# A change to a kernel

A Trainium2 kernel in Tile for eight cores. Each change is traced through the code before it is run; then its result is given, and at the end why.

## The inputs

From the reference program:

~~~python
D_MODEL = 1024
BATCH = 1
SEQ = 2048
DEPTH = 2
GRID_W = 64
CTX_LEN = 256
EPS = 1e-6
POOL_GROUPS = 4
POOL_WINDOWS = (2, 4, 8, 16)
POOL_WIDTH = D_MODEL // 4
POOL_GROUP_DIM = POOL_WIDTH // POOL_GROUPS
HEAD_DIM = 128
N_Q_HEADS = (D_MODEL - POOL_WIDTH) // HEAD_DIM
N_KV_HEADS = 2
ATT_WIDTH = N_Q_HEADS * HEAD_DIM
KV_WIDTH = N_KV_HEADS * HEAD_DIM
Q_BLOCK = 128
ROPE_THETA = 10000.0
ROPE_FREQS = HEAD_DIM // 4
EVEN_SPLITS = (POOL_WIDTH, 2 * POOL_WIDTH, 2 * POOL_WIDTH + ATT_WIDTH,
               2 * POOL_WIDTH + ATT_WIDTH + KV_WIDTH, 2 * POOL_WIDTH + ATT_WIDTH + 2 * KV_WIDTH)
EVEN_IN = 2 * POOL_WIDTH + 2 * ATT_WIDTH + 2 * KV_WIDTH
EVEN_MIX = POOL_WIDTH + ATT_WIDTH
HY_ORDER = 2
HY_WIDTH = 3 * D_MODEL // 4
HY_EMB = 33
HY_BANDS = (HY_EMB - 1) // 2
HY_HIDDEN = 64
HY_DECAY_TARGET = 1e-2
HY_FAST_DECAY = 0.3
HY_SLOW_DECAY = 1.5
FN_WIDTH = D_MODEL - HY_WIDTH
ODD_IN = (HY_ORDER + 2) * HY_WIDTH + 2 * FN_WIDTH
ODD_MIX = HY_WIDTH + FN_WIDTH
~~~

## The kernel

This version passes the check below. Parts that the changes do not touch are left out, as marked.

~~~python
import math
import numpy as np
import ml_dtypes
import concourse.bass as bass
import concourse.tile as tile
from concourse import mybir
BF = mybir.dt.bfloat16
FH = mybir.dt.float16
F32 = mybir.dt.float32
ALU = mybir.AluOpType
ACTF = mybir.ActivationFunctionType
AX = mybir.AxisListType
RG = [list(range(8))]
ALLAX = ("core_a", "core_b", "hbm")
NBF = ml_dtypes.bfloat16
DBG = None
def input_shard_spec():
    return {
        "x": (None, ALLAX, None),
        "ctx": (None, ALLAX, None),
        "w_mod": (None, None, ALLAX),
        "b_mod": (None, ALLAX),
    }
def _rope_consts():
    inv = 10000.0 ** (-np.arange(32, dtype=np.float64) / 32)
    t = np.arange(2048)
    row, col = t // 64, t % 64
    ang = np.stack([row[:, None] * inv, col[:, None] * inv], 1)
    cos = np.repeat(np.cos(ang)[:, :, None, :], 2, 2).reshape(2048, 128)
    sin = np.repeat(np.sin(ang)[:, :, None, :], 2, 2).reshape(2048, 128)
    cs = np.zeros((8, 128, 2, 288), np.float32)
    for r in range(8):
        cs[r, :, 0, :256] = cos[r * 256:(r + 1) * 256].T
        cs[r, :, 1, :256] = sin[r * 256:(r + 1) * 256].T
        cs[r, :, 0, 256:] = 1.0
    rot = np.zeros((128, 128), np.float32)
    for a in range(2):
        for f in range(32):
            i0, i1 = a * 64 + f, a * 64 + 32 + f
            rot[i1, i0] = -1.0
            rot[i0, i1] = 1.0
    return cs, rot
def _pool_consts():
    b = np.zeros((8, 128, 4, 3, 256), np.float32)
    for r in range(8):
        for g, w in enumerate((2, 4, 8, 16)):
            for j in range(256):
                t = r * 256 + j
                lo, hi = max(0, t - w // 2), min(2048, t + w // 2)
                c = 1.0 / (hi - lo)
                for s in range(lo, hi):
                    l = s - r * 256
                    v = c - (1.0 if s == t else 0.0)
                    if 0 <= l < 256:
                        b[r, l % 128, g, l // 128, j] += v
                    else:
                        rr, off = s // 256, s % 256
                        e = off if off < 8 else 8 + (off - 248)
                        b[r, rr * 16 + e, g, 2, j] += v
    return b.reshape(8, 128, 4 * 3 * 256)
def _edge_sel():
    s = np.zeros((8, 8, 4), np.float32)
    m = np.ones((8, 128, 2), np.float32)
    for r in range(8):
        if r > 0:
            s[r, r - 1, 0] = 1.0
        else:
            m[r, :, 0] = 0.0
        if r < 7:
            s[r, r + 1, 3] = 1.0
        else:
            m[r, :, 1] = 0.0
    return s, m
def _fft_consts():
    a16 = np.arange(16)
    a32 = np.arange(32)
    def stage_a(na):
        a = np.arange(na)
        w = np.zeros((na, 32))
        for r in range(32):
            f1 = r if r <= 16 else r - 16
            ph = 2 * np.pi * a * f1 / 32
            w[:, r] = np.cos(ph) if r <= 16 else -np.sin(ph)
        return w
    fa16 = np.zeros((8, 16, 8, 32))
# ... lines 86 to 99 left out
    for r in range(32):
        f1 = r if r <= 16 else r - 16
        ph = 2 * np.pi * a16 * f1 / 32
        if r == 0 or r == 16:
            v = np.cos(ph)
        elif r < 16:
            v = 2 * np.cos(ph)
        else:
            v = -2 * np.sin(ph)
        for c in range(4):
            wi[c, r, c, :] = v / 4096
    ga = np.zeros((16, 16))
    for r in range(16):
        f1 = r if r <= 8 else r - 8
        ph = 2 * np.pi * a16 * f1 / 16
        ga[:, r] = np.cos(ph) if r <= 8 else -np.sin(ph)
    fg = np.zeros((8, 16, 8, 16))
    for c in range(8):
        fg[c, :, c, :] = ga
    gb = np.zeros((128, 16, 3, 128))
    for f1 in range(16):
        th = 2 * np.pi * ((b[:, None] * (f1 + 16 * f2[None, :])) % 2048) / 2048
        gb[:, f1, 0] = np.cos(th)
        gb[:, f1, 1] = -np.sin(th)
        gb[:, f1, 2] = np.sin(th) if f1 <= 8 else -np.cos(th)
    return (fa16.reshape(128, 256), fa32.reshape(128, 128), fb.reshape(128, -1), ib.reshape(128, -1),
            wi.reshape(128, 64), fg.reshape(128, 128), gb.reshape(128, -1))
def _filter_consts():
    L = 2048
# ... lines 129 to 148 left out
def _fn_cs():
    k = np.arange(256)
    th = 2 * np.pi * (np.outer(k, k) % 256) / 256
    n = 1.0 / math.sqrt(2048.0 * 256.0)
    return np.stack([np.cos(th) * n, np.sin(th) * n], 1).reshape(256, 512)
def kernel(tc, ins, outs):
    nc = tc.nc
    dbg = DBG
    def inl(name, arr, dt=NBF):
        return nc.inline_tensor(np.ascontiguousarray(np.asarray(arr).astype(dt)), name=name)
    pid = nc.partition_id()
    cs_np, rot_np = _rope_consts()
    fa16, fa32, fb, ib, wi, fg, gb = _fft_consts()
# ... lines 162 to 176 left out
    evn = [0]
    from contextlib import ExitStack
    with ExitStack() as st:
        st.enter_context(nc.allow_low_precision("bf16 intermediates"))
        st.enter_context(nc.allow_non_contiguous_dma(reason="small parameter loads"))
        cp = st.enter_context(tc.sbuf_pool(name="const", bufs=1))
        wk = st.enter_context(tc.sbuf_pool(name="work", bufs=2))
        dp = st.enter_context(tc.tile_pool(name="dram", bufs=1, space=bass.MemoryType.DRAM))
        pp = st.enter_context(tc.psum_pool(name="psum", bufs=1))
        def ps(shape, dt=F32, tag="s", name="ps"):
            bufs = {"s": 5, "t": 2, "o": 1}[tag]
            return pp.tile(shape, dt, tag=tag, name=name, bufs=bufs)
        def T(shape, dt=BF, name="t", tag=None, pool=None, **kw):
            return (pool or cp).tile(shape, dt, name=name, tag=tag or name, **kw)
        def RING(shape, name, dt=BF):
            return cp.tile(shape, dt, name=name, tag="ring", bufs=4)
        def BIG(shape, name, dt=BF):
            return cp.tile(shape, dt, name=name, tag="big6", bufs=4)
        def evac(out_ap, in_ap):
            evn[0] += 1
            if evn[0] % 2:
                nc.scalar.copy(out_ap, in_ap)
            else:
                nc.vector.tensor_copy(out_ap, in_ap)
        def dump(name, ap):
            if dbg is not None and name in dbg:
                shape = list(ap.shape)
                d = nc.dram_tensor("dbg_" + name, shape, ap.dtype)
                nc.sync.dma_start(out=d[tuple(slice(None) for _ in shape)], in_=ap)
        man = ExitStack()
        man.enter_context(tc.manual_schedule(engines={mybir.EngineType.PE, mybir.EngineType.Activation, mybir.EngineType.DVE, mybir.EngineType.Pool, mybir.EngineType.SP}))
        sync = nc.sync
        cc_raw = T([128, 2, 8], name="cc_raw")
        bm = T([1, 2, 384], name="bm")
        nc.scalar.dma_start(out=cc_raw[:, 0, :], in_=ins["c"][0, :].rearrange("(p k) -> p k", k=8))
        nc.scalar.dma_start(out=cc_raw[:, 1, :], in_=ins["c_ctx"][:].rearrange("(p k) -> p k", k=8))
        wm = RING([128, 2, 8, 384], "wm")
        sync.dma_start(out=wm[:, 0, :, :], in_=ins["w_mod"][0, :, :].rearrange("(p k) n -> p k n", k=8))
        sync.dma_start(out=bm[:], in_=ins["b_mod"][:, :].unsqueeze(0))
        emb = wk.tile([33, 2, 2, 256], BF, name="emb", tag="sqj")
        sync.dma_start(out=emb[:].rearrange("p a b c -> p (a b c)"), in_=d_emb[bass.ds(pid, 1), :, :].rearrange("o p f -> (o p) f"))
        w1s = T([33, 64], name="w1s")
        w2s = T([128, 64], name="w2s")
# ... lines 220 to 232 left out
        for a, nm in enumerate(("hy_freq", "hy_b1", "hy_b2")):
            for i in range(2):
                nc.gpsimd.dma_start(out=rows[92 + a:93 + a, 64 * i:64 * (i + 1)], in_=ins[nm][0:1, :])
        sync.dma_start(out=rows[16:70, :], in_=ins["hy_conv_w"][0, :, :].rearrange("t (j p) -> (t j) p", p=128))
        sync.dma_start(out=rows[70:88, :], in_=ins["hy_conv_b"][0, :].rearrange("(j p) -> j p", p=128))
        sync.dma_start(out=rows[88:90, :], in_=ins["pool_scale"][0, :].rearrange("(j p) -> j p", p=128))
        FA16, FA32, WI, FG, ID, rot = sm[:, 0:256], sm[:, 256:384], sm[:, 384:448], sm[:, 448:576], sm[:, 576:704], sm[:, 704:832]
        w0v = ins["ev_w_in"][0, :, :].rearrange("(k p) n -> p k n", p=128)
        Wkv = RING([128, 8, 768], "Wkv")
        sync.dma_start(out=Wkv[:, :, 0:256], in_=w0v[:, :, 1280:1536])
        ones_b = T([128, 128], name="ones_b")
# ... lines 244 to 251 left out
        def rpow(out_ap, ss_ap, inv_n, post=1.0):
            p, n = ss_ap.shape
            tmp = wk.tile([128, 16], F32, name="rpt")
            nc.vector.tensor_scalar(tmp[:p, :n], ss_ap, inv_n / (post * post), 1e-6 / (post * post), op0=ALU.mult, op1=ALU.add)
            nc.gpsimd.tensor_tensor(out_ap, tmp[:p, :n], nhalf[:p, :n], op=ALU.pow)
        cth = wk.tile([128, 2, 8], F32, name="cth")
        nc.scalar.activation(cth[:], cc_raw[:], ACTF.Tanh, scale=0.5)
        cth2 = wk.tile([128, 2, 8], F32, name="cth2")
        nc.vector.tensor_scalar(cth2[:], cth[:], 0.5, 0.5, op0=ALU.mult, op1=ALU.add)
        cc = T([128, 8, 2], name="cc")
        nc.vector.tensor_tensor(cc[:].rearrange("p k s -> p s k"), cth2[:], cc_raw[:], op=ALU.mult)
        modp = T([128, 2, 2, 8, 2], F32, name="modp")
        gateb = T([128, 2, 1024], FH, name="gateb")
        m_alls = [None, None]
        def modulate_mm(l):
            m_loc = T([2, 384], FH, name="m_loc%d" % l)
            pm = ps([2, 384], tag="t")
            for k in range(8):
                nc.tensor.matmul(pm[:], cc[:, k, :], wm[:, l, k, :], start=(k == 0), stop=False)
            nc.tensor.matmul(pm[:], ones_b[0:1, 0:2], bm[0:1, l, :], start=False, stop=True)
            nc.vector.tensor_copy(m_loc[:], pm[:])
            return m_loc
        def modulate_x(l, m_loc):
            m_all = T([2, 8, 384], FH, name="m_all%d" % l, tag=("bigB", "hkT")[l])
            m_alls[l] = m_all
            with tc.collective(replica_groups=RG, shared_outs=[m_all[:]], sems=1) as c_:
                inc = c_.remote_dma_broadcast_einops(m_all[:], m_loc[:], remote_sem=c_.sems[0], repeat="R p f -> S p R f")
                c_.wait_inc(c_.sems[0], inc, acquire=[m_all[:]])
        def mrow(l, t):
            n0 = t * 128
            return m_alls[l][0:2, n0 // 384, n0 % 384:n0 % 384 + 128]
        def modparams(l):
            pm = ps([128, 16, 2], tag="t")
            for t in range(16):
                nc.tensor.matmul(pm[:, t, :], mrow(l, t), IDH[0:2, 0:2], start=True, stop=True)
            nc.vector.tensor_copy(modp[:, l, 0, :, :], pm[:, 0:8, :])
            sc1 = wk.tile([128, 8, 2], F32, name="sc1")
            nc.vector.tensor_scalar(sc1[:], pm[:, 8:16, :], 1.0, None, op0=ALU.add)
            nc.vector.tensor_tensor(modp[:, l, 1, :, :], sc1[:], prm[:, l * 8:(l + 1) * 8].unsqueeze(2).to_broadcast([128, 8, 2]), op=ALU.mult)
        def gates(l):
            for hh in range(2):
                pm = ps([128, 512], tag="t")
                for t in range(4):
                    nc.tensor.matmul(pm[:, t * 128:(t + 1) * 128], selg[:], mrow(l, 16 + hh * 4 + t), start=True, stop=True)
                nc.scalar.copy(gateb[:, l, hh * 512:(hh + 1) * 512], pm[:])
        m_loc0 = modulate_mm(0)
        sq_junk = wk.tile([128, 1024], BF, name="sqj", tag="sqj")
        for q in range(2):
            nc.scalar.activation(sq_junk[:], xt[:, q, :], ACTF.Square, accum_out=ss[:, q:q + 1])
        nc.scalar.activation(sq_junk[0:32, :], cxt[:], ACTF.Square, accum_out=ss[0:32, 2:3])
        rs = T([128, 4], F32, name="rs")
        rpow(rs[:, 0:3], ss[:, 0:3], 1.0 / 1024)
        modulate_x(0, m_loc0)
        nc.gpsimd.memset(Wkv[0:1, 0, 256:257], 0.0)
        sync.dma_start(out=Wkv[:, :, 256:512], in_=w0v[:, :, 1536:1792])
        sync.dma_start(out=Wkv[:, :, 512:768], in_=w0v[:, :, 0:256])
        cs = T([128, 2, 288], F32, name="cs", tag="cs")
        sync.dma_start(out=cs[:], in_=d_cs[bass.ds(pid, 1), :, :].rearrange("o p (a t) -> p (o a) t", a=2))
        w3s = T([128, 2, 96], name="w3s")
        sk0 = T([1, 2, 96], name="sk0")
        for o in range(2):
            for h in range(2):
                for i in range(2):
                    c0 = (o * 2 + i) * 768
                    sync.dma_start(out=w3s[64 * i:64 * (i + 1), o, h * 48:(h + 1) * 48].rearrange("p (j c) -> p j c", c=8),
                                   in_=ins["hy_w3"][0, :, c0:c0 + 768].rearrange("p (j s) -> p j s", s=128)[:, :, bass.ds(pid * 8 + h * 64, 8)])
                sync.dma_start(out=sk0[:, o, h * 48:(h + 1) * 48].rearrange("p (j c) -> p j c", c=8),
                               in_=ins["hy_skip"][0, o:o + 1, :].rearrange("p (j s) -> p j s", s=128)[:, :, bass.ds(pid * 8 + h * 64, 8)])
        Wq = RING([128, 8, 768], "Wq")
        sync.dma_start(out=Wq[:], in_=w0v[:, :, 512:1280])
        Wb = RING([128, 8, 768], "Wb")
        sync.dma_start(out=Wb[:], in_=w0v[:, :, 1792:2560])
        IDH = T([128, 128], FH, name="IDH")
        nc.vector.tensor_copy(IDH[:], ID)
        IDF = T([128, 128], F32, name="IDF")
        nc.vector.tensor_copy(IDF[:], ID)
        prm = T([128, 95], F32, name="prm")
        pp_ = ps([128, 95], BF, tag="o")
        nc.tensor.transpose(pp_[:], rows[:], ID[0:95, 0:95])
        nc.vector.tensor_copy(prm[:], pp_[:])
# ... lines 332 to 336 left out
        def u_h2a():
            fpf_ = fpf
            nc.vector.tensor_scalar(fpf_[:, 0:1], prm[:, 92:93], 1.0 / (2 * math.pi), None, op0=ALU.mult)
            nc.vector.tensor_scalar(fpf_[:, 1:3], prm[:, 93:95], fpf_[:, 0:1], None, op0=ALU.mult)
            p1 = ps([128, 256], tag="t")
            for i in range(2):
                for hl in range(2):
                    nc.tensor.matmul(p1[64 * i:64 * (i + 1), :], w1s[:], emb[:, i, hl, :], start=(hl == 0), stop=(hl == 1))
            sin_layer(h1f[:], p1[:], 1)
            nc.vector.tensor_copy(h1h[:], h1f[:])
            nc.vector.tensor_tensor(h1l[:], h1f[:], h1h[:], op=ALU.subtract)
        def u_h2b():
            p2 = ps([128, 256], tag="t")
            for i in range(2):
                sl = slice(64 * i, 64 * (i + 1))
                nc.tensor.matmul(p2[sl, :], w2s[sl, :], h1h[sl, :], start=True, stop=False)
                nc.tensor.matmul(p2[sl, :], w2s[sl, :], h1l[sl, :], start=False, stop=True)
            sin_layer(h2l[:], p2[:], 2)
        fpf = T([128, 4], F32, name="fpf")
        MAGIC = 12582912.0
        def sin_layer(out_t, pmm, bcol):
            u = wk.tile([128, 256], F32, name="fu", tag="sth")
            nc.vector.tensor_scalar(u[:], pmm, fpf[:, 0:1], fpf[:, bcol:bcol + 1], op0=ALU.mult, op1=ALU.add)
            r = wk.tile([128, 256], F32, name="fr", tag="tg")
            nc.vector.tensor_scalar(r[:], u[:], MAGIC, None, op0=ALU.add)
            nc.vector.scalar_tensor_tensor(u[:], r[:], MAGIC, u[:], op0=ALU.subtract, op1=ALU.subtract)
            nc.scalar.activation(out_t, u[:], ACTF.Sin, scale=-6.2831850)
        h1f = wk.tile([128, 256], F32, name="h1f", tag="tg")
        h1h = T([128, 256], name="h1h")
# ... lines 366 to 371 left out
        decay = fbuf[0:96, 2048:6144].rearrange("p (a n) -> p a n", a=2)
        with tc.collective(replica_groups=RG, shared_outs=[h2a], sems=1) as c_:
            inc = c_.remote_dma_broadcast_einops(h2a, h2l[:], remote_sem=c_.sems[0], repeat="R p f -> S p R f")
            c_.wait_inc(c_.sems[0], inc, acquire=[h2a])
        hT = T([128, 8, 288], FH, name="hT", tag="hT")
        pts = []
# ... lines 378 to 401 left out
        KV = T([128, 1088], FH, name="KV", tag="KV")
# ... lines 403 to 407 left out
        for h in range(2):
# ... lines 409 to 412 left out
            kb = wk.tile([128, 288], FH, name="qb", tag="qb")
            nc.scalar.copy(kb[:], pk[:])
            sq = wk.tile([128, 288], BF, name="qsq", tag="qsq")
# ... lines 416 to 418 left out
        def vproj(t, c0, n, out_ap, eng):
            m = 128 if t < 2 else 32
            pv = ps([128, 256], tag="t")
            for k in range(8):
                nc.tensor.matmul(pv[0:m, :], hT[:, k, t * 128:t * 128 + m], Wkv[:, k, c0:c0 + 256], start=(k == 0), stop=(k == 7))
            if eng:
                nc.vector.tensor_copy(out_ap, pv[0:m, :])
            else:
                nc.scalar.copy(out_ap, pv[0:m, :])
        vproj(0, 256, 256, KV[:, 576:832], 0)
        for h in range(2):
# ... lines 430 to 434 left out
            t1 = wk.tile([128, 288], F32, name="qt1", tag="qt1")
            nc.vector.tensor_tensor(t1[:], pks[h][:], Ct[:, 1, :], op=ALU.mult)
            t2 = wk.tile([128, 288], F32, name="qt2", tag="qt2")
# ... lines 438 to 446 left out
        ed_in = dp.tile([48, 256], FH, name="ed_in")
        ed_out = dp.tile([8, 48, 256], FH, name="ed_out")
# ... lines 449 to 465 left out
        with tc.collective(replica_groups=RG, shared_outs=[KVa[:], edv], sems=2) as c_:
            i1 = c_.remote_dma_broadcast_einops(KVa[:], KV[:], remote_sem=c_.sems[0], repeat="R p f -> S p R f")
            i2 = c_.remote_dma_broadcast_einops(edv, ed_in[:, :].rearrange("a b -> (a b)"), remote_sem=c_.sems[1], repeat="R c -> S (R c)")
            c_.wait_inc(c_.sems[0], i1, acquire=[KVa[:]])
            c_.wait_inc(c_.sems[1], i2, acquire=[edv])
        nc.gpsimd.memset(wm[0:1, 1, 0, 0:1], 0.0)
        sync.dma_start(out=wm[:, 1, :, :], in_=ins["w_mod"][1, :, :].rearrange("(p k) n -> p k n", k=8))
        qT = T([128, 6, 256], FH, name="qT", tag="qT")
        qss = ps([128, 16], tag="o")
        pend = None
        def q_rest(h, pk, kb, sq):
            pr = ps([128, 256])
            nc.tensor.matmul(pr[:], rotg[:, 0, :], kb[:, 0:256], start=True, stop=True)
            for t in range(2):
                nc.tensor.matmul(qss[:, h * 2 + t:h * 2 + t + 1], sq[:, t * 128:(t + 1) * 128], ones_b[:, 0:1], start=True, stop=True)
            t1 = wk.tile([128, 288], F32, name="qt1", tag="qt1")
            nc.vector.tensor_tensor(t1[:, 0:256], pk[:], Ct[:, 0, 0:256], op=ALU.mult)
            t2 = wk.tile([128, 288], F32, name="qt2", tag="qt2")
            nc.vector.tensor_tensor(t2[:, 0:256], pr[:], cs[:, 1, 0:256], op=ALU.mult)
            nc.vector.tensor_tensor(qT[:, h, :], t1[:, 0:256], t2[:, 0:256], op=ALU.add)
        for h in range(6):
# ... lines 487 to 489 left out
            kb = wk.tile([128, 288], FH, name="qb", tag="qb")
            nc.scalar.copy(kb[:, 0:256], pk[:])
            sq = wk.tile([128, 288], BF, name="qsq", tag="qsq")
# ... lines 493 to 505 left out
        CV = T([128, 2, 256], FH, name="CV")
# ... lines 507 to 519 left out
        def silu2(out_ap, in_ps, n, tag):
            th = wk.tile([128, 512], F32, name="sth", tag="sth")
            nc.scalar.activation(th[:, 0:n], in_ps, ACTF.Tanh, scale=0.5)
            nc.vector.scalar_tensor_tensor(out_ap, th[:, 0:n], 1.0, in_ps, op0=ALU.add, op1=ALU.mult)
        def kslice(h, b):
            if b < 4:
                return [(i * 256, KVa[:, 2 * b + i, h * 288:h * 288 + 256]) for i in range(2)]
            return [(0, KVa[:, :, h * 288 + 256:h * 288 + 288])]
        def vtile(h, kt):
            if kt < 16:
                return KVa[:, kt // 2, 576 + (kt % 2) * 256 + h * 128:576 + (kt % 2) * 256 + (h + 1) * 128]
            return CV[:, kt - 16, h * 128:(h + 1) * 128]
        bg = T([128, 2, 768], name="bg", tag="bg")
# ... lines 533 to 536 left out
        def silu_pair(out_ap, pv_ap, n):
            th = wk.tile([128, 512], F32, name="sth", tag="sth")
            nc.scalar.activation(th[:, 0:n], pv_ap, ACTF.Tanh, scale=0.5)
            yield
            nc.vector.scalar_tensor_tensor(out_ap, th[:, 0:n], 1.0, pv_ap, op0=ALU.add, op1=ALU.mult)
        def u_bg(t, c0, c1, tag="t"):
            pv = ps([128, 512], tag=tag)
            for k in range(8):
                nc.tensor.matmul(pv[:, 0:c1 - c0], hT[:, k, t * 128:(t + 1) * 128], Wb[:, k, c0:c1], start=(k == 0), stop=(k == 7))
            yield
            yield from silu_pair(bg[:, t, c0:c1], pv[:, 0:c1 - c0], c1 - c0)
        def u_ag(g):
            pv = ps([128, 256], tag="t")
            for k in range(8):
                nc.tensor.matmul(pv[:], wap[:, k * 256 + g * 128:k * 256 + (g + 1) * 128], hT[:, k, 0:256], start=(k == 0), stop=(k == 7))
            yield
            yield from silu_pair(ag[:, g, :], pv[:], 256)
        def u_pool(cg):
# ... lines 555 to 561 left out
            dT = wk.tile([128, 256], FH, name="dT", tag="qb")
# ... lines 563 to 566 left out
            nc.vector.scalar_tensor_tensor(yT[:, cg, :], py[:], psc[:, cg:cg + 1], ag[:, cg, :], op0=ALU.mult, op1=ALU.mult)
        def u_gate(l, hh):
            pm = ps([128, 512], tag="t")
            for t in range(4):
                nc.tensor.matmul(pm[:, t * 128:(t + 1) * 128], selg[:], mrow(l, 16 + hh * 4 + t), start=True, stop=True)
            yield
            nc.scalar.activation(gateb[:, l, hh * 512:(hh + 1) * 512], pm[:], ACTF.Copy, scale=0.5)
        def u_modp(l):
            yield
            yield
            modparams(l)
        def drain(g):
            for _ in g:
                pass
# ... lines 581 to 591 left out
        FB = T([128, 17, 3, 128], name="FB")
# ... lines 593 to 595 left out
        for hh in range(2):
            w_ = RING([128, 8, 512], "wo0")
            sync.dma_start(out=w_[:], in_=wov[:, :, hh * 512:(hh + 1) * 512])
            wo0.append(w_)
        w1v = ins["od_w_in"][0, :, :].rearrange("(k p) n -> p k n", p=128)
        W1 = {}
        def ldw1(nm, c0, c1):
            W1[nm] = RING([128, 8, c1 - c0], "W1" + nm)
            nc.sync.dma_start(out=W1[nm][:], in_=w1v[:, :, c0:c1])
        ldw1("v", 0, 768)
        ldw1("f", 3072, 3584)
        M = ps([128, 512], tag="o")
        def att_mm(h, q, b):
            sb = ps([128, 512]) if b < 4 else M[:, 0:256]
            for (o, kap) in kslice(h // 3, b):
                nc.tensor.matmul(sb[:, o:o + 256], qT[:, h, q * 128:(q + 1) * 128], kap, start=True, stop=True)
            return sb
        class Step:
            pass
        def att_max(s_, b):
            n = 512 if b < 4 else 256
            nc.vector.reduce_max(s_.mx5[:, b:b + 1], s_.S[b][:, 0:n], axis=AX.X)
        def att_bias(s_):
            mx = wk.tile([128, 2], F32, name="mx")
            hq = s_.h * 2 + s_.q
            nc.vector.reduce_max(mx[:, 0:1], s_.mx5[:, 0:5], axis=AX.X)
            nc.vector.tensor_scalar(mx[:, 1:2], mx[:, 0:1], nrq[:, hq:hq + 1], None, op0=ALU.mult)
            s_.mx = mx
        def att_exp(s_, b0, b1):
            hq = s_.h * 2 + s_.q
            if b0 == 0:
                s_.P = BIG([128, 2304], "P", FH)
                s_.l5 = wk.tile([128, 8], F32, name="l5")
            for b in range(b0, b1):
                n = 512 if b < 4 else 256
                nc.scalar.activation(s_.P[:, b * 512:b * 512 + n], s_.S[b][:, 0:n], ACTF.Exp, bias=s_.mx[:, 1:2], scale=rq[:, hq:hq + 1], accum_out=s_.l5[:, b:b + 1])
        def new_step(h, q):
            s_ = Step()
            s_.h, s_.q, s_.S = h, q, []
            s_.mx5 = wk.tile([128, 8], F32, name="mx5")
            return s_
        def att_T(s_, g3):
            if g3 == 0:
                s_.PT = BIG([128, 18, 128], "PT", FH)
            pt = ps([128, 6, 128], FH, tag="t")
            for i in range(6):
                kt = g3 * 6 + i
                nc.tensor.transpose(pt[:, i, :], s_.P[:, kt * 128:(kt + 1) * 128], IDH[:])
            return pt
        def att_pv(s_):
            po = M[:, 256:384]
            for kt in range(18):
                nc.tensor.matmul(po, s_.PT[:, kt, :], vtile(s_.h // 3, kt), start=(kt == 0), stop=(kt == 17))
            s_.po = po
        def att_norm(s_):
            li = wk.tile([128, 2], F32, name="li")
            nc.vector.reduce_sum(li[:, 0:1], s_.l5[:, 0:5], axis=AX.X)
            nc.vector.reciprocal(li[:, 1:2], li[:, 0:1])
            s_.yb = wk.tile([128, 128], FH, name="yb")
            nc.vector.scalar_tensor_tensor(s_.yb[:], s_.po, li[:, 1:2], bg[:, s_.q, s_.h * 128:(s_.h + 1) * 128], op0=ALU.mult, op1=ALU.mult)
        def att_yT(s_):
            pt = ps([128, 128], FH, tag="t")
            nc.tensor.transpose(pt[:], s_.yb[:], IDH[:])
            nc.vector.tensor_scalar(yT[:, 2 + s_.h, s_.q * 128:(s_.q + 1) * 128], pt[:], 0.5, None, op0=ALU.mult)
        x1 = T([128, 2, 1024], F32, name="x1")
        def u_wo(q, hh, n2):
            c0 = hh * 512 + n2 * 256
            pw_ = ps([128, 256], tag="t")
            for k in range(8):
                nc.tensor.matmul(pw_[:], yT[:, k, q * 128:(q + 1) * 128], wo0[hh][:, k, n2 * 256:(n2 + 1) * 256], start=(k == 0), stop=(k == 7))
            yield
            yield
            tg = wk.tile([128, 512], F32, name="tg", tag="tg")
            nc.vector.tensor_tensor(tg[:, 0:256], pw_[:], gateb[:, 0, c0:c0 + 256], op=ALU.mult)
            nc.gpsimd.tensor_tensor(x1[:, q, c0:c0 + 256], tg[:, 0:256], xt[:, q, c0:c0 + 256], op=ALU.add)
        steps = [(h, q) for q in range(2) for h in range(6)]
        fill = {1: [u_ag(0)], 2: [u_ag(1)], 3: [u_pool(0)], 4: [u_pool(1)], 5: [u_modp(1)], 6: [u_gate(1, 0)], 7: [u_gate(1, 1)],
# ... lines 673 to 682 left out
        for i_ in range(len(steps)):
            fl = fill.get(i_, [])
            def phase():
                for f in fl:
                    next(f, None)
            def smm(b):
                if nxt:
                    nxt.S.append(att_mm(nxt.h, nxt.q, b))
            def smax(b):
                if nxt:
                    att_max(nxt, b)
# ... lines 694 to 711 left out
            smm(4)
            nn = new_step(*steps[i_ + 2]) if i_ + 2 < len(steps) else None
            if nn:
                nn.S.append(att_mm(nn.h, nn.q, 0))
# ... lines 716 to 731 left out
        man = st.enter_context(ExitStack())
        man.enter_context(tc.manual_schedule(engines={mybir.EngineType.SP}))
        for hh in range(2):
            for n2 in range(2):
                drain(u_wo(1, hh, n2))
        dump("x1", x1[:])
        ldw1("g", 2304, 3072)
        ldw1("x1", 768, 1536)
        fcs = T([128, 2, 512], name="fcs", tag="cxt")
        nc.sync.dma_start(out=fcs[:], in_=d_fcs[:, :].rearrange("(k p) n -> p k n", p=128))
        fw = T([128, 2, 256], name="fw", tag="uF")
        nc.sync.dma_start(out=fw[:], in_=ins["fn_w"][0, :, :].rearrange("(k p) n -> p k n", p=128))
        FM = T([128, 2, 512], name="FM")
# ... lines 745 to 751 left out
        for q in range(2):
            sqj = wk.tile([128, 1024], BF, name="sqj", tag="sqj")
            nc.scalar.activation(sqj[:], x1[:, q, :], ACTF.Square, accum_out=ss1[:, q:q + 1])
        rs1 = T([128, 2], F32, name="rs1")
        rpow(rs1[:], ss1[:], 1.0 / 1024)
        xn1 = T([128, 2, 1024], FH, name="xn1", tag="yT")
        for q in range(2):
            nc.vector.tensor_scalar(xn1[:, q, :], x1[:, q, :], rs1[:, q:q + 1], None, op0=ALU.mult)
        Ee = T([8, 2, 1024], FH, name="Ee", tag="xt")
        with tc.collective(replica_groups=RG, shared_outs=[Ee[:]], sems=1) as c_:
            i1 = c_.remote_dma_broadcast_einops(Ee[:, 0, :], xn1[0:1, 0, :], remote_sem=c_.sems[0], repeat="R p d -> S (R p) d")
            i2 = c_.remote_dma_broadcast_einops(Ee[:, 1, :], xn1[127:128, 1, :], remote_sem=c_.sems[0], repeat="R p d -> S (R p) d")
            c_.wait_inc(c_.sems[0], i1 + i2, acquire=[Ee[:]])
        hT1 = T([128, 8, 258], FH, name="hT1", tag="hT")
        for k2 in range(4):
# ... lines 767 to 771 left out
            for kk in range(2):
                k = k2 * 2 + kk
                if kk == 0:
                    nc.scalar.activation(hT1[:, k, 1:257], pt[:, kk, :], ACTF.Identity, bias=modp[:, 1, 0, k, 0:1], scale=modp[:, 1, 1, k, 0:1])
                else:
                    nc.vector.tensor_scalar(hT1[:, k, 1:257], pt[:, kk, :], modp[:, 1, 1, k, 0:1], modp[:, 1, 0, k, 0:1], op0=ALU.mult, op1=ALU.add)
        pe = ps([128, 8, 2])
        for k in range(8):
            nc.tensor.matmul(pe[:, k, :], Ee[:, 1, k * 128:(k + 1) * 128], selt[:, 0:2], start=True, stop=False)
            nc.tensor.matmul(pe[:, k, :], Ee[:, 0, k * 128:(k + 1) * 128], selt[:, 2:4], start=False, stop=True)
        e1 = wk.tile([128, 8, 2], F32, name="e1")
        nc.vector.tensor_tensor(e1[:], pe[:], modp[:, 1, 1, :, 0:1].to_broadcast([128, 8, 2]), op=ALU.mult)
        e2 = wk.tile([128, 8, 2], F32, name="e2")
        nc.vector.tensor_tensor(e2[:], e1[:], modp[:, 1, 0, :, 0:1].to_broadcast([128, 8, 2]), op=ALU.add)
        nc.vector.tensor_tensor(hT1[:, :, 0:258:257], e2[:], mskt[:].unsqueeze(1).to_broadcast([128, 8, 2]), op=ALU.mult)
        psk = ps([96, 2], tag="o")
# ... lines 788 to 791 left out
        hkd = [dp.tile([96, 4096], BF, name="hkd%d" % o) for o in range(2)]
        nrm = T([96, 2, 4], F32, name="nrm")
        for o in range(2):
            hk = [BIG([96, 2048], "hk") for i in range(2)]
            for i in range(2):
                for ch in range(4):
# ... lines 798 to 800 left out
                hj = wk.tile([96, 1024], BF, name="hj", tag="sqj")
                for c2 in range(2):
                    nc.scalar.activation(hj[:], hk[i][:, c2 * 1024:(c2 + 1) * 1024], ACTF.Abs, accum_out=nrm[:, o, i * 2 + c2:i * 2 + c2 + 1])
            nr = wk.tile([96, 4], F32, name="nr")
            nc.vector.reduce_sum(nr[:, 0:1], nrm[:, o, :], axis=AX.X)
            nc.vector.tensor_scalar(nr[:, 1:2], nr[:, 0:1], 1e-6, None, op0=ALU.add)
            nc.vector.reciprocal(nr[:, 2:3], nr[:, 1:2])
            k0 = wk.tile([96, 1], F32, name="k0")
            nc.vector.scalar_tensor_tensor(k0[:], hk[0][:, 0:1], nr[:, 2:3], skt[:, o:o + 1], op0=ALU.mult, op1=ALU.add)
            for i in range(2):
                nc.vector.tensor_scalar(hk[i][:], hk[i][:], nr[:, 2:3], None, op0=ALU.mult)
            nc.vector.tensor_copy(hk[0][:, 0:1], k0[:])
            nc.vector.memset(hk[1][:, 0:1], 0.0)
            for i in range(2):
                nc.gpsimd.dma_start(out=hkd[o][:, i * 2048:(i + 1) * 2048], in_=hk[i][:])
        def proj(nm, col, lo, hi):
            p_ = ps([128, 258])
            for k in range(8):
                nc.tensor.matmul(p_[:, 0:hi - lo], W1[nm][:, k, col:col + 128], hT1[:, k, lo:hi], start=(k == 0), stop=(k == 7))
            return p_
        gt = T([128, 8, 256], name="gt", tag="xt")
        Fd = dp.tile([64, 2048], BF, name="Fd")
        def a2a(src, nj, dst):
            dview = dst[:, :].rearrange("(j i) t -> j i t", i=16)
            with tc.collective(replica_groups=RG, shared_outs=[dview], sems=1) as c_:
                i1 = c_.remote_dma_broadcast_einops(dview, src, remote_sem=c_.sems[0], rearrange="R (S i) j t -> S j i (R t)", sizes={"S": 8, "i": 16, "R": 8})
                c_.wait_inc(c_.sems[0], i1, acquire=[dview])
        def conv_group(g):
            U = T([128, 6, 256], name="U%d" % g, tag=("qT", "bg", "qT")[g])
            for j in range(6):
                p_ = proj(("v", "x1", "x2")[g], j * 128, 0, 258)
                jj = g * 6 + j
                t1 = wk.tile([128, 256], F32, name="cv1", tag="qt1")
                nc.scalar.activation(t1[:], p_[:, 1:257], ACTF.Identity, bias=prm[:, 70 + jj:71 + jj], scale=prm[:, 34 + jj:35 + jj])
                t2 = wk.tile([128, 256], F32, name="cv2", tag="qt2")
                nc.vector.scalar_tensor_tensor(t2[:], p_[:, 0:256], prm[:, 16 + jj:17 + jj], t1[:], op0=ALU.mult, op1=ALU.add)
                nc.vector.scalar_tensor_tensor(U[:, j, :], p_[:, 2:258], prm[:, 52 + jj:53 + jj], t2[:], op0=ALU.mult, op1=ALU.add)
            D = dp.tile([96, 2048], BF, name="D%d" % g)
            dview = D[:, :].rearrange("(h j c) t -> h j c t", h=2, c=8)
            with tc.collective(replica_groups=RG, shared_outs=[dview], sems=1) as c_:
                i1 = sum(c_.remote_dma_broadcast_einops(dview[h], U[h * 64:(h + 1) * 64], remote_sem=c_.sems[0], rearrange="R (S c) j t -> S j c (R t)") for h in range(2))
                c_.wait_inc(c_.sems[0], i1, acquire=[dview])
            Z = T([128, 12, 128], name="Z%d" % g, tag=("cs", "Ct", "kk_t")[g])
            nc.gpsimd.dma_start(out=Z[:], in_=D[:, :].rearrange("(q c) (a b) -> (c a) q b", c=8, b=128))
            return Z
        def gproj(js):
            for j in js:
                p_ = proj("g", j * 128, 1, 257)
                silu2(gt[:, j, :], p_[:, 0:256], 256, "g1")
# ... lines 850 to 854 left out
        PQ = T([128, 4, 256], name="PQ", tag="KV")
# ... lines 856 to 865 left out
        for o in range(2):
            hkT = T([128, 24, 128], name="hkT", tag="hkT")
            nc.gpsimd.dma_start(out=hkT[:], in_=hkd[o][:, :].rearrange("(q c) (a b) -> (c a) q b", c=4, b=128))
            Yk = BIG([128, 32, 96], "Yk")
            for g4 in range(6):
                py = ps([128, 4, 4, 32], tag="t")
# ... lines 872 to 882 left out
        GB = RING([128, 16, 3, 128], "GB")
        nc.sync.dma_start(out=GB[:].rearrange("p a b c -> p (a b c)"), in_=d_gb[:, :])
        Zx1 = conv_group(1)
        ldw1("x2", 1536, 2304)
        IB = RING([128, 17, 3, 128], "IB")
        nc.sync.dma_start(out=IB[:].rearrange("p a b c -> p (a b c)"), in_=d_ib[:, :])
        Zx2 = conv_group(2)
        dump("Zv", Zv[:])
        dump("Zx2", Zx2[:])
        wo1 = []
        for hh in range(2):
            w_ = RING([128, 8, 512], "wo1")
            nc.sync.dma_start(out=w_[:], in_=ins["od_w_out"][0, :, :].rearrange("(k p) n -> p k n", p=128)[:, :, hh * 512:(hh + 1) * 512])
            wo1.append(w_)
        Fin = T([128, 8, 128], name="Fin", tag="cxt")
        nc.gpsimd.dma_start(out=Fin[:], in_=Fd[:, :].rearrange("(q c) (a b) -> (c a) q b", c=8, b=128))
        man.close()
        man = st.enter_context(ExitStack())
        man.enter_context(tc.manual_schedule(engines={mybir.EngineType.PE, mybir.EngineType.Activation, mybir.EngineType.DVE, mybir.EngineType.Pool, mybir.EngineType.SP}))
        YF = BIG([128, 16, 64], "YF")
        OF = BIG([32, 128, 16], "OF")
        yr = T([128, 8, 256], name="yr", tag="hT")
        yT1 = T([128, 8, 256], name="yT1", tag="yT")
        cw = T([128, 8, 2, 2, 96], name="cw", tag="hkT")
        def four_a(g4):
            py = ps([128, 4, 8, 16])
            for i in range(4):
                nc.tensor.matmul(py[:, i, :, :].rearrange("p c r -> p (c r)"), Fin[:, g4 * 4 + i, :], FG, start=True, stop=True)
            nc.vector.tensor_copy(YF[:, :, g4 * 32:(g4 + 1) * 32].rearrange("p r c -> p c r"), py[:].rearrange("p q c r -> p (q c) r"))
        def four_b(f4):
            po_ = ps([32, 4, 128])
            for fi in range(4):
                f1 = f4 * 4 + fi
                rr = f1 if f1 <= 8 else 16 - f1
                has_im = 1 <= rr <= 7
                ri = 8 + rr
                terms = [(YF[:, rr, 0:32], 0)]
                if has_im:
                    terms.append((YF[:, ri, 0:32], 2 if f1 <= 8 else 1))
                terms.append((YF[:, rr, 32:64], 1))
                if has_im:
                    terms.append((YF[:, ri, 32:64], 0 if f1 <= 8 else 2))
                for n_, (lh, m_) in enumerate(terms):
                    nc.tensor.matmul(po_[:, fi, :], lh, GB[:, f1, m_, :], start=(n_ == 0), stop=(n_ == len(terms) - 1))
            nc.scalar.copy(OF[:, :, f4 * 4:(f4 + 1) * 4].rearrange("p b f -> p f b"), po_[:])
        def conv_a(Y, z, g2):
            py = ps([128, 2, 8, 32])
            for i in range(2):
                nc.tensor.matmul(py[:, i, :, :].rearrange("p c r -> p (c r)"), z[:, g2 * 2 + i, :], FA16, start=True, stop=True)
            (nc.vector.tensor_copy, nc.scalar.copy)[g2 % 2](Y[:, :, g2 * 16:(g2 + 1) * 16].rearrange("p r c -> p c r"), py[:].rearrange("p q c r -> p (q c) r"))
        pairs = [[f for f in (2 * i, 2 * i + 1) if f < 17] for i in range(9)]
        def conv_b(Y, i):
            fs = pairs[i]
            pz = ps([128, 2, 2, 96])
            for n_, f1 in enumerate(fs):
                dftb(nc, pz[:, n_, :, :], Y, FB, f1)
            zb = cw[:, i % 4]
            nc.scalar.copy(zb[:, 0:len(fs)], pz[:, 0:len(fs)])
            return zb
        def conv_pw(o, i, zb):
            fs = pairs[i]
            nf = len(fs)
            Ko = Kf[:, fs[0]:fs[0] + nf, :, o * 96:(o + 1) * 96]
            A = wk.tile([128, 2, 2, 96], BF, name="pA", tag="qsq")
            nc.vector.tensor_tensor(A[:, 0:nf], zb[:, 0:nf, 0:1, :].to_broadcast([128, nf, 2, 96]), Ko, op=ALU.mult)
            B = wk.tile([128, 2, 2, 96], BF, name="pB", tag="qt1")
            nc.vector.tensor_tensor(B[:, 0:nf], zb[:, 0:nf, 1:2, :].to_broadcast([128, nf, 2, 96]), Ko, op=ALU.mult)
            Pp = cw[:, 4 + i % 4]
            nc.vector.tensor_tensor(Pp[:, 0:nf, 0, :], A[:, 0:nf, 0, :], B[:, 0:nf, 1, :], op=ALU.subtract)
            nc.vector.tensor_tensor(Pp[:, 0:nf, 1, :], A[:, 0:nf, 1, :], B[:, 0:nf, 0, :], op=ALU.add)
            return Pp
        def conv_c(Pp, i):
            fs = pairs[i]
            pu = ps([128, 2, 2, 96])
            for n_, f1 in enumerate(fs):
                nc.tensor.matmul(pu[:, n_, 0, :], IB[:, f1, 0, :], Pp[:, n_, 0, :], start=True, stop=False)
                nc.tensor.matmul(pu[:, n_, 0, :], IB[:, f1, 2, :], Pp[:, n_, 1, :], start=False, stop=True)
                if 1 <= f1 <= 15:
                    nc.tensor.matmul(pu[:, n_, 1, :], IB[:, f1, 0, :], Pp[:, n_, 1, :], start=True, stop=False)
                    nc.tensor.matmul(pu[:, n_, 1, :], IB[:, f1, 1, :], Pp[:, n_, 0, :], start=False, stop=True)
            return pu
        def conv_u(U, pu, i):
            fs = pairs[i]
            f0, nf = fs[0], len(fs)
            if 1 <= i <= 7:
                nc.scalar.copy(U[:].rearrange("p c (h r) -> p r h c", h=2)[:, f0:f0 + nf], pu[:, 0:nf])
            else:
                nc.scalar.copy(U[:, :, f0:f0 + nf].rearrange("p c r -> p r c"), pu[:, 0:nf, 0, :])
                if i == 0:
                    nc.scalar.copy(U[:, :, 17], pu[:, 1, 1, :])
        four = [lambda f4=f4: four_b(f4) for f4 in range(4)]
        for g2 in range(6):
            if g2 == 0:
                Y = BIG([128, 32, 96], "Y")
            conv_a(Y, Zv, g2)
        four_a(0)
        four_a(1)
        zn1 = T([128, 12, 128], name="zn1", tag="cs")
        for o in range(2):
            U = BIG([128, 96, 32], "Uu")
            zbs = {0: conv_b(Y, 0), 1: conv_b(Y, 1)}
            pus = {}
            for i in range(9):
                Pp = conv_pw(o, i, zbs[i])
                if i + 2 < 9:
                    zbs[i + 2] = conv_b(Y, i + 2)
                pus[i] = conv_c(Pp, i)
                if i:
                    conv_u(U, pus[i - 1], i - 1)
            conv_u(U, pus[8], 8)
            UT = BIG([128, 24, 128], "UT")
            for g8 in range(3):
                pt = ps([128, 8, 128], BF, tag="t")
                for i in range(8):
                    q = g8 * 8 + i
                    nc.tensor.transpose(pt[:, i, :], U[:, q * 4:(q + 1) * 4, :].rearrange("p c r -> p (c r)"), ID)
                (nc.vector.tensor_copy, nc.scalar.copy)[g8 % 2](UT[:, g8 * 8:(g8 + 1) * 8, :], pt[:])
            Xg = Zx1 if o == 0 else Zx2
            zn = BIG([128, 12, 128], "zn") if o == 0 else zn1
            for g3 in range(3):
                if o == 0:
                    four.pop(0)()
                pz = ps([128, 4, 128])
                for hh in range(2):
                    nc.tensor.matmul(pz[hh * 64:(hh + 1) * 64, :, :].rearrange("p a b -> p (a b)"), WI, UT[:, g3 * 8 + hh:g3 * 8 + 8:2, :], start=True, stop=True)
                nc.vector.tensor_tensor(zn[:, g3 * 4:(g3 + 1) * 4, :], pz[:], Xg[:, g3 * 4:(g3 + 1) * 4, :], op=ALU.mult)
            if o == 0:
                Y = BIG([128, 32, 96], "Y")
                for g2 in range(6):
                    conv_a(Y, zn, g2)
                    if g2 == 0:
                        four.pop(0)()
                rvf = yr[:, 6:8, :]
                with tc.collective(replica_groups=RG, shared_outs=[rvf], sems=1) as c_:
                    i1 = c_.remote_dma_broadcast_einops(rvf, OF[:].rearrange("p a b -> p (a b)"), remote_sem=c_.sems[0], rearrange="R (j i) (S t) -> S (R i) j t", sizes={"S": 8, "i": 16, "R": 8})
                    c_.wait_inc(c_.sems[0], i1, acquire=[rvf])
        rvh = yr[:, 0:6, :]
        with tc.collective(replica_groups=RG, shared_outs=[rvh], sems=1) as c_:
            i1 = 0
            for h in range(2):
                for a in range(2):
                    i1 += c_.remote_dma_broadcast_einops(yr[h * 64:(h + 1) * 64, 0:6, a * 128:(a + 1) * 128], zn1[a:128:2, h * 6:(h + 1) * 6, :], remote_sem=c_.sems[0], rearrange="R (c S) j b -> S (R c) j b", sizes={"S": 8, "R": 8})
            c_.wait_inc(c_.sems[0], i1, acquire=[rvh])
        dump("zn1", zn1[:])
        nc.vector.tensor_tensor(yT1[:, 6:8, :], yr[:, 6:8, :], gt[:, 6:8, :], op=ALU.mult)
        for q in range(2):
            nc.vector.tensor_tensor(yT1[:, 0:6, q * 128:(q + 1) * 128], yr[:, 0:6, q * 128:(q + 1) * 128], gt[:, 0:6, q * 128:(q + 1) * 128], op=ALU.mult)
        dump("yT1", yT1[:])
        man.close()
        man = st.enter_context(ExitStack())
        man.enter_context(tc.manual_schedule(engines={mybir.EngineType.SP}))
        fgr = T([1, 1024], name="fgr", tag="cxn")
        nc.sync.dma_start(out=fgr[:], in_=ins["final_g"][:].unsqueeze(0))
        fgb = T([128, 1024], name="fgb", tag="cxt")
        for hh in range(2):
            pf = ps([128, 512])
            nc.tensor.matmul(pf[:], ones_b[0:1, :], fgr[0:1, hh * 512:(hh + 1) * 512], start=True, stop=True)
            evac(fgb[:, hh * 512:(hh + 1) * 512], pf[:])
        ss2 = T([128, 2], F32, name="ss2")
        rs2 = T([128, 2], F32, name="rs2")
        for q in range(2):
            x2 = BIG([128, 1024], "x2", F32)
            fin = BIG([128, 1024], "fin")
            for hh in range(2):
                pw_ = ps([128, 512])
                for k in range(8):
                    nc.tensor.matmul(pw_[:], yT1[:, k, q * 128:(q + 1) * 128], wo1[hh][:, k, :], start=(k == 0), stop=(k == 7))
                tg = wk.tile([128, 512], F32, name="tg", tag="tg")
                nc.vector.tensor_tensor(tg[:], pw_[:], gateb[:, 1, hh * 512:(hh + 1) * 512], op=ALU.mult)
                nc.vector.tensor_tensor(x2[:, hh * 512:(hh + 1) * 512], tg[:], x1[:, q, hh * 512:(hh + 1) * 512], op=ALU.add)
            sqj = wk.tile([128, 1024], BF, name="sqj", tag="sqj")
            nc.scalar.activation(sqj[:], x2[:], ACTF.Square, accum_out=ss2[:, q:q + 1])
            rpow(rs2[:, q:q + 1], ss2[:, q:q + 1], 1.0 / 1024)
            nc.vector.scalar_tensor_tensor(fin[:], x2[:], rs2[:, q:q + 1], fgb[:], op0=ALU.mult, op1=ALU.mult)
            fall = T([128, 8, 1024], name="fall", tag="bigB")
            with tc.collective(replica_groups=RG, shared_outs=[fall[:]], sems=1) as c_:
                i1 = c_.remote_dma_broadcast_einops(fall[:], fin[:], remote_sem=c_.sems[0], repeat="R p d -> S p R d")
                c_.wait_inc(c_.sems[0], i1, acquire=[fall[:]])
            nc.sync.dma_start(out=out[0, :, :].rearrange("(r q p) d -> p r q d", p=128, q=2)[:, :, q, :], in_=fall[:])
def dftb(nc, pz, Y, FB, f1):
    has_im = 1 <= f1 <= 15
    nc.tensor.matmul(pz[:, 0, :], FB[:, f1, 0, :], Y[:, f1, :], start=True, stop=not has_im)
    if has_im:
        nc.tensor.matmul(pz[:, 0, :], FB[:, f1, 1, :], Y[:, 16 + f1, :], start=False, stop=True)
        nc.tensor.matmul(pz[:, 1, :], FB[:, f1, 0, :], Y[:, 16 + f1, :], start=True, stop=False)
    nc.tensor.matmul(pz[:, 1, :], FB[:, f1, 2, :], Y[:, f1, :], start=not has_im, stop=True)
~~~

## The check

Each version is built for the chip and then run in the instruction-level simulator with its race detector on. The run must end, and the outputs must be finite and agree with the reference within bounds. A version can fail by a data race, a semaphore race, a deadlock, NaN or inf, wrong values, a read of memory that it has not written, or a refusal by the build. The simulator fills memory that was never written with NaN and refuses most reads of bytes that still belong to an earlier tile. Tile gives a tile its slot at its first write; tiles of one tag take their slots in the order in which the code first writes them, while other ready work may be reordered; a deadlock over slots is found when the kernel is built.

## Change 1, to the kernel above

~~~diff
--- before.py
+++ after.py
@@ -4,6 +4,8 @@
 import concourse.bass as bass
 import concourse.tile as tile
 from concourse import mybir
+from concourse.libnrt import PhysicalAddress
+from concourse.replica_groups import get_dma_mask_from_physical, logical_to_physical_core_id
 BF = mybir.dt.bfloat16
 FH = mybir.dt.float16
 F32 = mybir.dt.float32
@@ -970,6 +972,10 @@
                 nc.scalar.copy(U[:, :, f0:f0 + nf].rearrange("p c r -> p r c"), pu[:, 0:nf, 0, :])
                 if i == 0:
                     nc.scalar.copy(U[:, :, 17], pu[:, 1, 1, :])
+        fall0 = T([128, 8, 1024], name="fall0", tag="bigB")
+        fall1a = RING([128, 6, 1024], "fall1a")
+        nc.gpsimd.memset(fall0[:], 0.0)
+        nc.gpsimd.memset(fall1a[:], 0.0)
         four = [lambda f4=f4: four_b(f4) for f4 in range(4)]
         for g2 in range(6):
             if g2 == 0:
@@ -1012,6 +1018,8 @@
                     conv_a(Y, zn, g2)
                     if g2 == 0:
                         four.pop(0)()
+                fall1b = BIG([128, 2, 1024], "fall1b")
+                nc.gpsimd.memset(fall1b[:], 0.0)
                 rvf = yr[:, 6:8, :]
                 with tc.collective(replica_groups=RG, shared_outs=[rvf], sems=1) as c_:
                     i1 = c_.remote_dma_broadcast_einops(rvf, OF[:].rearrange("p a b -> p (a b)"), remote_sem=c_.sems[0], rearrange="R (j i) (S t) -> S (R i) j t", sizes={"S": 8, "i": 16, "R": 8})
@@ -1040,25 +1048,39 @@
             evac(fgb[:, hh * 512:(hh + 1) * 512], pf[:])
         ss2 = T([128, 2], F32, name="ss2")
         rs2 = T([128, 2], F32, name="rs2")
-        for q in range(2):
-            x2 = BIG([128, 1024], "x2", F32)
-            fin = BIG([128, 1024], "fin")
-            for hh in range(2):
-                pw_ = ps([128, 512])
-                for k in range(8):
-                    nc.tensor.matmul(pw_[:], yT1[:, k, q * 128:(q + 1) * 128], wo1[hh][:, k, :], start=(k == 0), stop=(k == 7))
-                tg = wk.tile([128, 512], F32, name="tg", tag="tg")
-                nc.vector.tensor_tensor(tg[:], pw_[:], gateb[:, 1, hh * 512:(hh + 1) * 512], op=ALU.mult)
-                nc.vector.tensor_tensor(x2[:, hh * 512:(hh + 1) * 512], tg[:], x1[:, q, hh * 512:(hh + 1) * 512], op=ALU.add)
-            sqj = wk.tile([128, 1024], BF, name="sqj", tag="sqj")
-            nc.scalar.activation(sqj[:], x2[:], ACTF.Square, accum_out=ss2[:, q:q + 1])
-            rpow(rs2[:, q:q + 1], ss2[:, q:q + 1], 1.0 / 1024)
-            nc.vector.scalar_tensor_tensor(fin[:], x2[:], rs2[:, q:q + 1], fgb[:], op0=ALU.mult, op1=ALU.mult)
-            fall = T([128, 8, 1024], name="fall", tag="bigB")
-            with tc.collective(replica_groups=RG, shared_outs=[fall[:]], sems=1) as c_:
-                i1 = c_.remote_dma_broadcast_einops(fall[:], fin[:], remote_sem=c_.sems[0], repeat="R p d -> S p R d")
-                c_.wait_inc(c_.sems[0], i1, acquire=[fall[:]])
-            nc.sync.dma_start(out=out[0, :, :].rearrange("(r q p) d -> p r q d", p=128, q=2)[:, :, q, :], in_=fall[:])
+        every = [fall0[:], fall1a[:], fall1b[:]]
+        with tc.collective(replica_groups=RG, shared_outs=every, sems=2) as c_:
+            for q in range(2):
+                x2 = BIG([128, 1024], "x2", F32)
+                fin = T([128, 1024], name="fin%d" % q, tag=("qT", "bg")[q])
+                for hh in range(2):
+                    pw_ = ps([128, 512])
+                    for k in range(8):
+                        nc.tensor.matmul(pw_[:], yT1[:, k, q * 128:(q + 1) * 128], wo1[hh][:, k, :], start=(k == 0), stop=(k == 7))
+                    tg = wk.tile([128, 512], F32, name="tg", tag="tg")
+                    nc.vector.tensor_tensor(tg[:], pw_[:], gateb[:, 1, hh * 512:(hh + 1) * 512], op=ALU.mult)
+                    nc.vector.tensor_tensor(x2[:, hh * 512:(hh + 1) * 512], tg[:], x1[:, q, hh * 512:(hh + 1) * 512], op=ALU.add)
+                sqj = wk.tile([128, 1024], BF, name="sqj", tag="sqj")
+                nc.scalar.activation(sqj[:], x2[:], ACTF.Square, accum_out=ss2[:, q:q + 1])
+                rpow(rs2[:, q:q + 1], ss2[:, q:q + 1], 1.0 / 1024)
+                nc.vector.scalar_tensor_tensor(fin[:], x2[:], rs2[:, q:q + 1], fgb[:], op0=ALU.mult, op1=ALU.mult)
+                falls = [fall0[:]] if q == 0 else [fall1a[:], fall1b[:]]
+                slot = [fall0[:, r, :] if q == 0 else fall1a[:, r, :] if r < 6 else fall1b[:, r - 6, :] for r in range(8)]
+                for arm in tc.SwitchCoreId([mybir.EngineType.Pool]):
+                    rank, first, total = arm.logical % 8, arm.logical - arm.logical % 8, 0
+                    home = PhysicalAddress.from_phys(logical_to_physical_core_id(first, arm.node_id_4), node_id=arm.node_id_4)
+                    c_.remote_dma(slot[rank], fin[:], remote_sem=c_.sems[q], pid=home.pnc, routing_id=home.rid, dma_engine_mask=get_dma_mask_from_physical(arm.pa.phys, home.phys))
+                    if rank == 0:
+                        for r in range(8):
+                            src = logical_to_physical_core_id(first + r, arm.node_id_4)
+                            total += bin(get_dma_mask_from_physical(src, home.phys)).count("1")
+                        c_.wait_inc(c_.sems[q], total, acquire=falls)
+                ov = out[0, :, :].rearrange("(r q p) d -> p r q d", p=128, q=2)
+                r0 = 0
+                for fl_ in falls:
+                    n_ = fl_.shape[1]
+                    nc.sync.dma_start(out=ov[:, r0:r0 + n_, q, :], in_=fl_)
+                    r0 += n_
 def dftb(nc, pz, Y, FB, f1):
     has_im = 1 <= f1 <= 15
     nc.tensor.matmul(pz[:, 0, :], FB[:, f1, 0, :], Y[:, f1, :], start=True, stop=not has_im)
~~~

### Trace

1. Hunks in order.
 - Imports: `PhysicalAddress`, `get_dma_mask_from_physical`, `logical_to_physical_core_id`.
 - Before the convolutions: `fall0` [128,8,1024] bf16 in tag `bigB`, `fall1a` [128,6,1024] in `ring`, each with a Pool memset of 0.
 - In the `o == 0` tail: `fall1b` [128,2,1024] in `big6`, with a Pool memset, ahead of the `rvf` collective.
 - The tail: one collective with two semaphores replaces two collectives. `fin0`/`fin1` move from `big6` to tags `qT`/`bg`. The broadcast becomes one `remote_dma` per core to the rank 0 core. Only rank 0 waits. `out` is stored from `fall0` for q=0 and from `fall1a`+`fall1b` for q=1.

2. Sizes per partition. `fall0` is 8·1024·2 = 16384 bytes, the same as the removed `fall` in `bigB`. `fall1a` is 12288, and `IB` in the same tag is 17·3·128·2 = 13056. `fall1b` is 4096, against 6144 for `Y`. `fin` is 2048 against 3072 for `U`. No tag grows, so there is no question of space.

3. Does `ring` have a slot for `fall1a`? It has four slots. At the memset `GB`, `IB`, `wo1[0]` and `wo1[1]` hold all four. The memset must therefore wait for `GB`, whose readers are the four `four_b` calls. Three are popped in the `o == 0` g3 loop, and the last after `conv_a(Y, zn, 0)`. Pool is in the manual schedule, so everything later on Pool waits too: the `fall1b` memset, then whatever `rvf` needs there. The work up to the fourth `four_b` is matmuls, transposes, copies on ScalarE and VectorE, and `conv_pw` and the multiplies into `zn` on `nc.vector`. None of it is on Pool after the memset. `Fin` was loaded by an earlier `nc.gpsimd.dma_start`. So `GB` is freed, the memset runs, and this wait closes without a cycle.

4. Does `big6` close? First writes in order: `YF`, `OF`, `Y`, `Uu`, `UT`, `zn`, `Y`, `fall1b`, `Uu`, `UT`, `x2`, `x2`. `YF`, `OF`, `Y`, `Uu` fill four slots.
 - `UT` takes the first `Y`'s slot after `conv_b(Y, 8)`.
 - `zn` takes `Uu`'s after the transposes.
 - The second `Y` takes `UT`'s after the g3 loop. Held now: `YF`, `OF`, `zn`, `Y`.
 - The fourth `four_b` frees `YF`, which gives `fall1b` a slot. `conv_a` with g2=5 frees `zn`, which gives the second `Uu` one.
 - The second `UT` takes the second `Y`'s slot, or `OF`'s after the send.
 `fall1b` stays to the end, leaving three slots. By the tail `Y`, `Uu` and `OF` are finished, so both `x2` tiles have room. The removal of `fin` from this tag helps.

5. Could the early `fall0` memset close a cycle through `bigB`? Printed users are `m_all0`, which ends with `modparams(0)`/`gates(0)`, and the old `fall`. The tags of `KVa` and `Kf` are in left-out lines. `KVa` ends with attention and would be harmless. Were `Kf` in `bigB`, the `fall0` memset would wait for `conv_pw` of `o == 1`. Behind it on Pool, `fall1b` must be first-written before the second `Uu`, while the `o == 1` chain needs `conv_u` to free PSUM. That would be a deadlock. No printed line puts `Kf` there; the point remains an open risk and no finding.

6. `fin0` in `qT`: the last printed owner is `U2`, read by the sends in `conv_group(2)`, whose `c_.wait_inc` precedes `Zx2`. `fin1` in `bg`: the owner is `U1`, likewise sent long before. Both slots are free, and the two distinct tags let the q=1 result be written while q=0 is still being sent.

7. Can a peer's write overtake rank 0's memsets? The three tiles are named in `shared_outs=every`, and the collective opens after all three memsets. Peers wait for a collective's ready signals, so a peer may write only once the owner offers the tiles. The memsets write SBUF from Pool, which is legal.

8. Destinations. For q=0 core r writes `fall0[:, r, :]`. For q=1, r=0..5 write `fall1a[:, r, :]`, and r=6,7 write `fall1b[:, 0, :]` and `fall1b[:, 1, :]`. The eight slots are disjoint. `fin` [128,1024] matches each slot.

9. Semaphores. q=0 uses `c_.sems[0]` and q=1 uses `c_.sems[1]`, so increments from one pass cannot meet the other's wait. This agrees with the Trainium skill's DMA page, which warns that two transfers in flight on one semaphore can satisfy a wait early. `total` sums the popcount of `get_dma_mask_from_physical(src, home.phys)` over eight sources; the sender passes that function of `arm.pa.phys` as its mask. Count and mask match if each selected engine adds one. The same page says each participating engine's last descriptor posts a +1; it gives no rule for this remote call, so the count is consistent rather than proved.

10. The store on rank 0. `c_.wait_inc(..., acquire=falls)` is in the arm, and the `nc.sync.dma_start` that reads `fl_` follows the switch. Acquired tiles give the store a dependency on the wait. For q=1, `ov[:, 0:6]` comes from `fall1a` and `ov[:, 6:8]` from `fall1b`, covering all eight ranks. Every element of `out` is written once.

11. What do ranks 1 to 7 store? They have no incoming data and no wait; their `fall` tiles hold the memset zeros. Their reads are of written memory and finite, so there is no NaN and no unwritten read. Their own `out` is nevertheless all zeros, where the earlier version stored the full result on every core. Whether the comparison takes rank 0's copy or all eight is not in the printed lines. The memsets serve only to make those zeros legal, so the change is built around a result collected on one core.

12. Weighing. Slots, sizes, semaphores and destinations all close on the printed lines. Two doubts remain: zeros in `out` on seven cores, giving F if every copy is compared, and the unseen owner of `bigB`, giving D. The riskiest new access is rank 0's store of the remotely written tiles, closed by `c_.wait_inc(c_.sems[q], total, acquire=falls)`. The forecast is a pass, with wrong values as the main alternative.

Verdict before the run: it passes the check (chance of passing: 60 in 100).

### Result

The version passed the check.

## Why change 1 passed

A near version read memory that it had not written, or went out of bounds:

~~~text
concourse.bass_interp.WorkerFailure: Worker process crashed during simulation: 2 (exit code 1), 4 (exit code 1), 5 (exit code 1), 7 (exit code 1)
Worker 2 raised RuntimeError: Attempt to read data for sbuf tensor fall_3452 (id: 371) accessed memory that's potentially conflicting with
- KVa_462 (line 192, id: 70)
(The other workers' errors are in this exception's `raised`, and on stderr.)
~~~

From that version to this one:

~~~diff
--- before.py
+++ after.py
@@ -973,4 +973,8 @@
                 if i == 0:
                     nc.scalar.copy(U[:, :, 17], pu[:, 1, 1, :])
+        fall0 = T([128, 8, 1024], name="fall0", tag="bigB")
+        fall1a = RING([128, 6, 1024], "fall1a")
+        nc.gpsimd.memset(fall0[:], 0.0)
+        nc.gpsimd.memset(fall1a[:], 0.0)
         four = [lambda f4=f4: four_b(f4) for f4 in range(4)]
         for g2 in range(6):
@@ -1015,4 +1019,6 @@
                     if g2 == 0:
                         four.pop(0)()
+                fall1b = BIG([128, 2, 1024], "fall1b")
+                nc.gpsimd.memset(fall1b[:], 0.0)
                 rvf = yr[:, 6:8, :]
                 with tc.collective(replica_groups=RG, shared_outs=[rvf], sems=1) as c_:
@@ -1043,30 +1049,37 @@
         ss2 = T([128, 2], F32, name="ss2")
         rs2 = T([128, 2], F32, name="rs2")
-        for q in range(2):
-            x2 = BIG([128, 1024], "x2", F32)
-            fin = BIG([128, 1024], "fin")
-            for hh in range(2):
-                pw_ = ps([128, 512])
-                for k in range(8):
-                    nc.tensor.matmul(pw_[:], yT1[:, k, q * 128:(q + 1) * 128], wo1[hh][:, k, :], start=(k == 0), stop=(k == 7))
-                tg = wk.tile([128, 512], F32, name="tg", tag="tg")
-                nc.vector.tensor_tensor(tg[:], pw_[:], gateb[:, 1, hh * 512:(hh + 1) * 512], op=ALU.mult)
-                nc.vector.tensor_tensor(x2[:, hh * 512:(hh + 1) * 512], tg[:], x1[:, q, hh * 512:(hh + 1) * 512], op=ALU.add)
-            sqj = wk.tile([128, 1024], BF, name="sqj", tag="sqj")
-            nc.scalar.activation(sqj[:], x2[:], ACTF.Square, accum_out=ss2[:, q:q + 1])
-            rpow(rs2[:, q:q + 1], ss2[:, q:q + 1], 1.0 / 1024)
-            nc.vector.scalar_tensor_tensor(fin[:], x2[:], rs2[:, q:q + 1], fgb[:], op0=ALU.mult, op1=ALU.mult)
-            fall = T([128, 8, 1024], name="fall", tag="bigB")
-            with tc.collective(replica_groups=RG, shared_outs=[fall[:]], sems=1) as c_:
+        every = [fall0[:], fall1a[:], fall1b[:]]
+        with tc.collective(replica_groups=RG, shared_outs=every, sems=2) as c_:
+            for q in range(2):
+                x2 = BIG([128, 1024], "x2", F32)
+                fin = T([128, 1024], name="fin%d" % q, tag=("qT", "bg")[q])
+                for hh in range(2):
+                    pw_ = ps([128, 512])
+                    for k in range(8):
+                        nc.tensor.matmul(pw_[:], yT1[:, k, q * 128:(q + 1) * 128], wo1[hh][:, k, :], start=(k == 0), stop=(k == 7))
+                    tg = wk.tile([128, 512], F32, name="tg", tag="tg")
+                    nc.vector.tensor_tensor(tg[:], pw_[:], gateb[:, 1, hh * 512:(hh + 1) * 512], op=ALU.mult)
+                    nc.vector.tensor_tensor(x2[:, hh * 512:(hh + 1) * 512], tg[:], x1[:, q, hh * 512:(hh + 1) * 512], op=ALU.add)
+                sqj = wk.tile([128, 1024], BF, name="sqj", tag="sqj")
+                nc.scalar.activation(sqj[:], x2[:], ACTF.Square, accum_out=ss2[:, q:q + 1])
+                rpow(rs2[:, q:q + 1], ss2[:, q:q + 1], 1.0 / 1024)
+                nc.vector.scalar_tensor_tensor(fin[:], x2[:], rs2[:, q:q + 1], fgb[:], op0=ALU.mult, op1=ALU.mult)
+                falls = [fall0[:]] if q == 0 else [fall1a[:], fall1b[:]]
+                slot = [fall0[:, r, :] if q == 0 else fall1a[:, r, :] if r < 6 else fall1b[:, r - 6, :] for r in range(8)]
                 for arm in tc.SwitchCoreId([mybir.EngineType.Pool]):
                     rank, first, total = arm.logical % 8, arm.logical - arm.logical % 8, 0
                     home = PhysicalAddress.from_phys(logical_to_physical_core_id(first, arm.node_id_4), node_id=arm.node_id_4)
-                    c_.remote_dma(fall[:, rank, :], fin[:], remote_sem=c_.sems[0], pid=home.pnc, routing_id=home.rid, dma_engine_mask=get_dma_mask_from_physical(arm.pa.phys, home.phys))
+                    c_.remote_dma(slot[rank], fin[:], remote_sem=c_.sems[q], pid=home.pnc, routing_id=home.rid, dma_engine_mask=get_dma_mask_from_physical(arm.pa.phys, home.phys))
                     if rank == 0:
                         for r in range(8):
                             src = logical_to_physical_core_id(first + r, arm.node_id_4)
                             total += bin(get_dma_mask_from_physical(src, home.phys)).count("1")
-                        c_.wait_inc(c_.sems[0], total, acquire=[fall[:]])
-            nc.sync.dma_start(out=out[0, :, :].rearrange("(r q p) d -> p r q d", p=128, q=2)[:, :, q, :], in_=fall[:])
+                        c_.wait_inc(c_.sems[q], total, acquire=falls)
+                ov = out[0, :, :].rearrange("(r q p) d -> p r q d", p=128, q=2)
+                r0 = 0
+                for fl_ in falls:
+                    n_ = fl_.shape[1]
+                    nc.sync.dma_start(out=ov[:, r0:r0 + n_, q, :], in_=fl_)
+                    r0 += n_
 def dftb(nc, pz, Y, FB, f1):
     has_im = 1 <= f1 <= 15
~~~

The likeliest break was the store to `out` on the seven cores that receive nothing. Every `remote_dma` goes to `home`, the core of rank 0, yet the `nc.sync.dma_start` after the switch runs on all eight and reads the whole `fall` tiles.

The near version did the same with `fall` and nothing local wrote it. Its message, for worker 2, says that the read of `fall` touched bytes that still belong to `KVa`. Workers 2, 4, 5 and 7 crashed, and none of them is rank 0 if workers are numbered by core (likely).

Among the lines that differ, those that remove this fault are `nc.gpsimd.memset(fall0[:], 0.0)` and the memsets of `fall1a` and `fall1b`; the split tiles, the second semaphore and the new tags of `fin` write nothing into the `fall` tiles of the seven cores. Each writes its whole tile on every core, so the bytes belong to the new tile before the store. The rule comes from the check: most reads of bytes that still belong to an earlier tile are refused. A wait cannot replace the write, since `wait_inc` writes nothing into the `fall` tiles.

The memsets stand before the collective that names the tiles in `shared_outs`. On rank 0 the store depends on the acquired tiles, so it waits for the peers' data.

On a chip. No chip run of this version is shown, and a pass in the simulator leaves that open.

The trace in hindsight. The forecast was right; step 11 decided it: "their `fall` tiles hold the memset zeros".

Step 4 is false: "`YF`, `OF`, `Y`, `Uu` fill four slots". `conv_a` writes `Y` before `four_a` writes `YF`, and `OF` is first written by the first `four_b`, after `UT`. The order is `Y`, `YF`, `Uu`, `UT`, `OF`, `zn`, so `OF`, not `UT`, takes the first `Y`'s slot. The rest still closes.

Step 11 is false in "no wait", and step 1 in "Only rank 0 waits": the join pads the other arms, and a store after the switch waits for the largest count. Step 12 calls rank 0's store the riskiest new access; the near version's message fits the same store on a core that receives nothing.

Steps 5 and 9 rested on left-out lines or a guess. The pass settles both doubts of step 12 for the simulator; the message puts `KVa` in those bytes.

To carry over. When a broadcast to all cores becomes a send to one, check every read that still runs on the other cores: most need a local write of their tile first, unless the read is kept off those cores.
